# A change to a kernel

A Trainium2 kernel in raw Bass. Each change is traced through the code before it is run; then its result is given, and at the end why.

## The inputs

From the reference program:

~~~python
D_MODEL = 1024
BATCH = 1
SEQ = 256
DEPTH = 2
DEC_BATCH = 8
DEC_SEQ = 4
PAST_LEN = 1024
PAGE_SIZE = 128
N_A_LAYERS = DEPTH // 2
N_B_LAYERS = DEPTH - N_A_LAYERS
EPS = 1e-6
NEG = -1e30
CHUNK = 128
D_AV = 2 * D_MODEL
A_GROUPS = 8
A_GROUP_DIM = D_AV // A_GROUPS
HEAD_DIM = 64
WINDOWS = (128, 512, 2048)
DILATIONS = (1, 4, 16)
N_GROUPS_B = len(WINDOWS)
HPG = 4
N_HEADS_B = N_GROUPS_B * HPG
ATT_W = N_HEADS_B * HEAD_DIM
PEER_HEADS = 8
N_KEYS = 128
N_EXPERTS = N_KEYS * N_KEYS
D_QUERY = 256
D_HALF = D_QUERY // 2
PEER_TOPK = 16
PEER_BLOCK = 256
kernel_name = "yoco_gmlp_dilated_peer_step"
_drawn_inputs = setup_inputs
def setup_inputs(seed: int = 0) -> dict:
    key = jax.random.key(seed)
    ks = jax.random.split(key, 24)
    f32 = jnp.float32
    def nrm(k, shape, scale):
        return jax.random.normal(k, shape, f32) * scale
    def gain(k, shape):
        return 1.0 + 0.05 * jax.random.normal(k, shape, f32)
    lens = [min(w, PAST_LEN) for w in WINDOWS]
    return {
        'x_prompt': nrm(ks[0], (BATCH, SEQ, D_MODEL), 1.0),
        'x_sample': nrm(ks[1], (DEC_BATCH, DEC_SEQ, D_MODEL), 1.0),
        'cache_kv_w128': nrm(ks[2], (DEC_BATCH, lens[0], 2, HPG, HEAD_DIM), 1.0),
        'cache_kv_w512': nrm(ks[3], (DEC_BATCH, lens[1], 2, HPG, HEAD_DIM), 1.0),
        'cache_kv_w2048': nrm(ks[4], (DEC_BATCH, lens[2], 2, HPG, HEAD_DIM), 1.0),
        'a_norm': gain(ks[5], (N_A_LAYERS, D_MODEL)),
        'a_w_in': nrm(ks[6], (N_A_LAYERS, D_MODEL, 2 * D_AV), D_MODEL ** -0.5),
        'a_v_norm': gain(ks[7], (N_A_LAYERS, D_AV)),
        'a_w_s': nrm(ks[8], (N_A_LAYERS, A_GROUPS, CHUNK, CHUNK), 0.5 * CHUNK ** -0.5),
        'a_b_s': 1.0 + 0.1 * jax.random.normal(ks[9], (N_A_LAYERS, A_GROUPS, CHUNK), f32),
        'a_w_out': nrm(ks[10], (N_A_LAYERS, D_AV, D_MODEL), D_AV ** -0.5),
        'kv_norm': gain(ks[11], (D_MODEL,)),
        'w_kv': nrm(ks[12], (D_MODEL, 2 * ATT_W), D_MODEL ** -0.5),
        'b_norm': gain(ks[13], (N_B_LAYERS, D_MODEL)),
        'b_w_q': nrm(ks[14], (N_B_LAYERS, D_MODEL, ATT_W), D_MODEL ** -0.5),
        'b_w_o': nrm(ks[15], (N_B_LAYERS, ATT_W, D_MODEL), ATT_W ** -0.5),
        'ffn_norm': gain(ks[16], (DEPTH, D_MODEL)),
        'peer_w_q': nrm(ks[17], (DEPTH, D_MODEL, PEER_HEADS * D_QUERY), D_MODEL ** -0.5),
        'peer_sub_keys': nrm(ks[18], (DEPTH, 2, N_KEYS, D_HALF), D_HALF ** -0.5),
        'peer_u': nrm(ks[19], (DEPTH, N_EXPERTS, D_MODEL), D_MODEL ** -0.5),
        'peer_v': nrm(ks[20], (DEPTH, N_EXPERTS, D_MODEL), PEER_HEADS ** -0.5),
        'final_norm': gain(ks[21], (D_MODEL,)),
    }
def setup_inputs(seed=0):
    import zlib
    import numpy as np
    out = dict(_drawn_inputs(seed))
    spreads = {}
    factors = {'b_norm': 3.868}
    for name, (base, spread) in spreads.items():
        noise = np.random.default_rng([zlib.crc32(name.encode()), seed]).standard_normal(out[name].shape)
        drawn = base * np.exp(spread * noise) if base else spread * noise
        out[name] = __import__('jax').numpy.asarray(drawn.astype(out[name].dtype))
    for name, factor in factors.items():
        out[name] = (out[name] * factor).astype(out[name].dtype)
    return out
~~~

## The kernel

This version passes the check below. Parts that the changes do not touch are left out, as marked.

~~~python
from contextlib import ExitStack
import numpy as np
import concourse.bass as bass
from concourse import mybir
F32 = mybir.dt.float32
F16 = mybir.dt.float16
F32R = mybir.dt.float32r
U32 = mybir.dt.uint32
ACT = mybir.ActivationFunctionType
ALU = mybir.AluOpType
AXX = mybir.AxisListType.X
P = 128
D = 1024
DC = D // P
NPROMPT, NB, NS = 256, 8, 4
NSAMP = NB * NS
T = NPROMPT + NSAMP
TILES = [(0, 128), (128, 128), (256, 32)]
EPS = 1e-6
DAV = 2 * D
FC = DAV // P
AG = 8
HP = 16
PH = 8
SH = 2
TOP = 16
NK = 128
NQ = 4
EQ = NK // NQ
GT = 8
NGG = T // GT
NX = 4
GR = NGG // 2
WINDOWS_OF_GATES = [(0, 15), (3, 15), (0, 15), (0, 15)]
LEAD = 2
RH = 2
CREDIT = 3
GATE_PARTS = 2
GATE_SCALE = 2.0 ** 14
NG, HPG, HD = 3, 4, 64
WINDOWS = (128, 512, 2048)
DILS = (1, 4, 16)
NHB = NG * HPG
AW = NHB * HD
AC = AW // P
PAST = 1024
SLOPES = [float(np.float32(2.0 ** (-8.0 * (i + 1) / NHB))) for i in range(NHB)]
CK = [128, 128, 64]
CS = [1, 4, 4]
COFF = [0, 256, 1280]
KV = 2304
SCOLS = sum(CK) + NG * NSAMP
BLK = 2048
R = 4
HBLK = BLK // 2
HI_SLOTS, LO_SLOTS = 4, 2
HI_LEAD, LO_LEAD = 3, 2
SPLIT = 7 * EQ
CCHUNKS = [(0, 1), (1, 3), (3, 6), (6, 10), (10, 14), (14, 19), (19, 25), (25, 32)]
STAGES = [("up", 1, 0, None), ("down", 0, 1, (0, [0, 1, 2], {0: [3], 1: [4, 5], 2: [6], 3: [7]})),
# ... lines 61 to 63 left out
BIG = -3.0e38
TO_ACT = [("v", 12), ("u", FC), ("q0", HP), ("s0", 9), ("U0", NK),
          ("qb", AC), ("qn", 2), ("k", AC), ("vn", 9), ("sp", 2), ("pp", 20),
          ("q1", HP), ("s1", 9), ("U1", NK)]
TO_DVE = [("na", 1), ("gate", FC), ("wo", DC), ("n0", 1), ("e0", 3), ("V0", NQ * DC),
          ("nb", 1), ("qk", 48), ("sc", 3), ("ps", 24), ("ob", DC), ("n1", 1), ("e1", 3),
          ("V1", NQ * DC), ("nf", 1)]
def due(done, of, q):
    first, last = WINDOWS_OF_GATES[q]
    return min(GR, max(0, (16 * done - first * of) * GR // ((last - first) * of)))
def gated_after(q):
    out = {h: [] for h in range(EQ + 1)}
    for it in range(2):
        for s in range(128):
            for j in range(due(s, 128, q), due(s + 1, 128, q)):
                out[16 * it + s // 8 + 1].append(GR * it + j)
    return out
def share(k, of, n):
    return k * n // of
def starts(stages):
    at, out = 0, {}
    for name, n in stages:
        out[name] = at
        at += n
    return out
def build(nc, i, o):
    A0, D0 = starts(TO_ACT), starts(TO_DVE)
    with ExitStack() as ctx:
        def sem(name):
            return ctx.enter_context(nc.semaphore(name))
        cursor = {"at": (nc.sbuf_base + 31) // 32 * 32}
        def at_address(name, at, shape, dt=F32):
            return nc.alloc_sbuf_tensor_at(name, shape, dt, offset=at)
        def place(name, shape, dt=F32):
            at = cursor["at"]
            size = int(np.prod(shape[1:])) * (2 if dt == F16 else 4)
            cursor["at"] = at + (size + 31) // 32 * 32
            return at_address(name, at, shape, dt), at
        xT, _ = place("xT", [P, DC, T])
# ... lines 103 to 107 left out
        mid, mid_at = place("mid", [P, 3 * DAV])
# ... lines 109 to 116 left out
        stat, _ = place("stat", [P, 16])
        warm, _ = place("warm", [P, 8])
        halves, _ = place("halves", [P, 2, T], F16)
        parts, _ = place("parts", [P, GATE_PARTS, T], F16)
        iota_twice, _ = place("iota_twice", [P, NK, 2], F16)
        iota_top, _ = place("iota_top", [P, TOP])
        ident, _ = place("ident", [P, P])
        ident_r, _ = place("ident_r", [NSAMP, NSAMP], F32R)
        ones, _ = place("ones", [P, P])
        gains, _ = place("gains", [P, 6, DC])
        hots, hots_at = place("hots", [P, 1664])
        work = at_address("work", hots_at, [P, 5632])
        C_hi, shared_at = place("C_hi", [P, EQ, T], F32R)
        cursor["at"] = hots_at + 4 * 5632
        hT, _ = place("hT", [P, DC, T])
        rs, _ = place("rs", [P, 3, T])
        slots, slots_at = place("slots", [P, 3, T])
        q_lo = at_address("q_lo", slots_at, [NSAMP, AW], F32R)
        skT, _ = place("skT", [P, 2, 2, NK])
        sbias, _ = place("sbias", [P, SCOLS])
        q_hi, _ = place("q_hi", [NSAMP, AW], F32R)
        cursor["at"] = max(cursor["at"], shared_at + 4 * EQ * T)
        assert cursor["at"] <= nc.sbuf_usable_end
        ps = ctx.enter_context(nc.psum_tensor("ps", [P, 8, 512], F32))
        def view(t, at, *shape, parts=P):
            n = int(np.prod(shape))
            v = t[0:parts, at:at + n]
            if len(shape) == 1:
                return v
            names = "abcd"[:len(shape)]
            return v.rearrange(f"p ({' '.join(names)}) -> p {' '.join(names)}",
                               **{c: s for c, s in zip(names, shape)})
# ... lines 149 to 161 left out
        S = view(big, EQ * T, HP, NK)
# ... lines 163 to 178 left out
        C = view(big, 0, 2, EQ, T)
        aq = view(wide, 0, AC, T)
        ak = view(wide, AC * T, AC, T)
        Sk = view(wide, 2 * AC * T, NG, P)
        Ss = view(wide, 2 * AC * T + 384, SCOLS)
        av = view(mid, 0, 3, AW)
        dist = view(mid, 2304, NG, 2, 256)
        Pps = [view(mid, 3840, NG, 256), view(work, 0, NG, 256)]
        PpTs = [view(mid, 4608, 6, P), view(work, 768, 6, P)]
        PsT = view(mid, 5376, 6, P)
        Vc = view(big, 0, NB, KV)
        Kc = Vc
        prod = view(work, 0, 16, HD)
        hkv = view(work, 1536, DC, T)
        qn = slots[0:NSAMP].rearrange("p a b -> p (a b)")[:, 0:AW]
        landed = [sem(f"landed{r}") for r in range(R)]
# ... lines 195 to 197 left out
        act_full, act_free = sem("act_full"), sem("act_free")
        dve_full, dve_free = sem("dve_full"), sem("dve_free")
# ... lines 200 to 212 left out
        exp_in, exp_out = sem("exp_in"), sem("exp_out")
        slot_ready = sem("slot_ready")
        hot_ready = sem("hot_ready")
        gate_full, gate_free = sem("gate_full"), sem("gate_free")
        dstep = sem("dstep")
        q_parts = sem("q_parts")
        samples_full, samples_out = sem("samples_full"), sem("samples_out")
        vc_loaded, dist_loaded = sem("vc_loaded"), sem("dist_loaded")
        k_landed = [sem(f"k_landed{b}") for b in range(NB)]
        k_used = sem("k_used")
        sm_in, sm_exp, sm_out = sem("sm_in"), sem("sm_exp"), sem("sm_out")
        pp_in, pp_exp, pp_out = sem("pp_in"), sem("pp_exp"), sem("pp_out")
        moved = sem("moved")
# ... lines 226 to 259 left out
        def _(pool):
# ... lines 261 to 267 left out
            pool.dma_start(wsp, i["wsp"]).then_inc(mix_loaded, 16)
            pool.dma_start(wss[0:NSAMP], i["wss"]).then_inc(mix_loaded, 16)
            pool.dma_start(maskp, i["maskp"]).then_inc(mix_loaded, 16)
            pool.dma_start(masks[0:NSAMP], i["masks"]).then_inc(mix_loaded, 16)
            def early_lower_parts(e0):
                def ring_round(it):
                    for k in range(2 * R):
                        n = e0 + k
                        pool.wait_ge(ehi_made, n + 1 if it is None else it * (2 * R) + (n + 1))
                        if n >= LO_SLOTS or it is not None:
                            begun = n - LO_SLOTS + 2
                            pool.wait_ge(ehalves_begun, begun if it is None else it * (2 * R) + begun)
                        pool.tensor_tensor(ew_lo[:, k % LO_SLOTS, :], ring[:, k // 2, (k % 2) * HBLK:(k % 2 + 1) * HBLK],
                                           ew_hi[:, k % HI_SLOTS, :], ALU.subtract).then_inc(elo_made, 1)
# ... lines 282 to 291 left out
            def load_cache(dst, b, which, done):
                for g in range(NG):
                    n, s = CK[g], CS[g]
                    rows = cache[g][b].rearrange("(r s) k c -> r s k c", r=n)[:, 0:s, which, :]
                    d = dst[0:n, COFF[g]:COFF[g] + s * 256].rearrange("p (s c) -> p s c", s=s)
                    pool.dma_start(d, rows).then_inc(done, 16)
# ... lines 298 to 317 left out
        def _(pe):
            state = {"block": 0, "half": 0}
            def arrived(n, i4=None, rounds=0):
                want = 16 * (n // R + 1)
                pe.wait_ge(landed[n % R], want if i4 is None else i4 * (16 * rounds) + want)
                return n % R
            def act_bank(stage, k):
                if k < 4:
                    if A0[stage] > 0:
                        pe.wait_ge(act_free, A0[stage])
                else:
                    pe.wait_ge(act_free, A0[stage] + k - 3)
                return k % 4
            def dve_bank(stage, k):
                if k < 4:
                    if D0[stage] > 0:
                        pe.wait_ge(dve_free, D0[stage])
                else:
                    pe.wait_ge(dve_free, D0[stage] + k - 3)
                return 4 + k % 4
            def mean_square(stage, nth):
                b = dve_bank(stage, 0)
                for c in range(DC):
                    pe.wait_ge(squares, (nth - 1) * NX + c * NX // DC + 1)
                    last = pe.matmul(ps[:, b, 0:T], ones[:], hT[:, c, :], start=(c == 0), stop=(c == DC - 1))
                last.then_inc(dve_full, 1)
# ... lines 344 to 453 left out
                def gate_groups(q, done, of, it):
                    if q is None:
                        return
                    nth = layer * NQ + q
                    for j in range(due(done, of, q), due(done + 1, of, q)):
                        pe.wait_ge(hot_ready, it * GR + (nth * NGG + j + 1))
                        pe.wait_ge(gate_free, it * GR + (nth * NGG + j - 1 + CREDIT))
                        for t in range(GT):
                            for c in range(GATE_PARTS):
                                g = pe.matmul(ps[:, 6 + j % 2, t * EQ:(t + 1) * EQ], hot1[:, j % RH, t // 2, :, t % 2],
                                              hot2[:, j % RH, c, t // 2, :, t % 2], start=(c == 0), stop=(c == GATE_PARTS - 1))
                        g.then_inc(gate_full, 1)
# ... lines 466 to 482 left out
                def product(out, h, tile, hi, lo, start, stop):
                    at = slice(tile * P, (tile + 1) * P)
                    one = pe.matmul(out, w_hi[:, h % HI_SLOTS, at], hi, start=start, stop=False)
                    two = pe.matmul(out, w_hi[:, h % HI_SLOTS, at], lo, start=False, stop=False)
                    if tile == 0:
                        if h % 2 == 0:
                            one.then_inc(blocks_begun, 1)
                        two.then_inc(halves_begun, 1)
                    return pe.matmul(out, w_lo[:, h % (2 * R), at], hi, start=False, stop=stop)
# ... lines 492 to 548 left out
            def spread_queries(first, last_):
                for n in range(first, last_):
                    b_, g, pr = n // 6, n // 2 % 3, n % 2
                    b = dve_bank("qk", n)
                    for j in range(2):
                        tok = NS * b_ + 2 * pr + j
                        for k, part in enumerate((q_hi, q_lo)):
                            last = pe.matmul(ps[:, b, j * 256:(j + 1) * 256],
                                             ident_r[:, tok:tok + 1].broadcast_to((NSAMP, P)),
                                             part[:, g * 256:(g + 1) * 256], start=(k == 0), stop=(k == 1))
                    last.then_inc(dve_full, 1)
# ... lines 560 to 577 left out
            for fg in range(3):
# ... lines 579 to 589 left out
                state["block"] += 1
            pe.wait_ge(k_used, NB)
            b = dve_bank("sc", 0)
            at = 0
# ... lines 594 to 600 left out
                    for g in range(NG):
                        row = par * HD
                        last = pe.matmul(ps[32 * h:32 * h + 32, b, g * NSAMP:(g + 1) * NSAMP],
                                         aq[row:row + HD, 2 * g + h // 2, NPROMPT:T],
                                         ak[row:row + HD, 2 * g + h // 2, NPROMPT:T], start=True, stop=True)
                last.then_inc(dve_full, 1)
            def prompt_scores(u):
                h, m = u // 2, u % 2
                row = (h % 2) * HD
                for g in range(NG):
                    b = dve_bank("ps", 3 * u + g)
                    pe.matmul(ps[:, b, 0:P * (m + 1)], aq[row:row + HD, 2 * g + h // 2, m * P:(m + 1) * P],
                              ak[row:row + HD, 2 * g + h // 2, 0:P * (m + 1)],
                              start=True, stop=True).then_inc(dve_full, 1)
            prompt_scores(0)
            prompt_scores(1)
            pe.wait_ge(sm_out, 1)
            b = act_bank("sp", 0)
# ... lines 619 to 622 left out
            last.then_inc(act_full, 1)
            b = act_bank("sp", 1)
            for g in range(NG):
                last = pe.transpose(ps[0:NSAMP, b, g * P:(g + 1) * P], Ss[:, at:at + NSAMP], ident[:])
                at += NSAMP
            last.then_inc(act_full, 1)
            def sample_products():
                for g in range(NG):
                    for pr in range(2):
                        dst = ps[:, 3, (g * 2 + pr) * 64:(g * 2 + pr + 1) * 64]
                        dst3 = dst.rearrange("p (j t) -> p j t", j=2)
                        yield pe.matmul(dst, av[0:NSAMP, 2, g * 256 + pr * P:g * 256 + (pr + 1) * P],
                                        PsT[0:NSAMP, 3 + g, pr * 64:(pr + 1) * 64], start=True, stop=False,
                                        skip_group_check=True)
                        prob = PsT[0:CK[g], g, pr * 64:(pr + 1) * 64].rearrange("p (j t) -> p j t", j=2)
                        for b_ in range(NB):
                            for s in range(CS[g]):
                                w = NS // CS[g]
                                t0 = NS * b_ + s * w
                                at = COFF[g] + s * 256 + pr * P
                                yield pe.matmul(dst3[:, :, t0:t0 + w], Vc[0:CK[g], b_, at:at + P],
                                                prob[:, :, t0:t0 + w], start=False,
                                                stop=(b_ == NB - 1 and s == CS[g] - 1), skip_group_check=True)
            pe.wait_ge(act_free, A0["pp"])
            pe.wait_ge(vc_loaded, 16 * NG * NB)
            sample = sample_products()
            nsample = 2 * sum(1 + NB * s for s in CS)
            def sample_share(k):
                last = None
                for _ in range(share(k, 16, nsample), share(k + 1, 16, nsample)):
                    last = next(sample)
                return last
            def unit_bank(kk):
                if kk >= 3:
                    pe.wait_ge(act_free, A0["pp"] + kk - 2)
                return kk % 3
            kk = 0
            for u in range(8):
                h, m = u // 2, u % 2
                if u + 2 < 8:
                    prompt_scores(u + 2)
                sample_share(2 * u)
                pe.wait_ge(pp_out, u + 1)
                for half in range(m + 1):
                    b = unit_bank(kk)
                    kk += 1
                    for g in range(NG):
                        last = pe.transpose(ps[:, b, g * P:(g + 1) * P], Pps[m][:, g, half * P:(half + 1) * P], ident[:])
                    last.then_inc(act_full, 1)
                last = sample_share(2 * u + 1)
                if u == 7:
                    last.then_inc(samples_full, 1)
                pe.wait_ge(act_free, A0["pp"] + kk)
                b = unit_bank(kk)
                kk += 1
                row = (h % 2) * HD
                for g in range(NG):
                    f0 = g * 256 + h * HD
                    for half in range(m + 1):
                        last = pe.matmul(ps[row:row + HD, b, g * P:(g + 1) * P], av[:, half, f0:f0 + HD],
                                         PpTs[m][:, half * 3 + g, :], start=(half == 0), stop=(half == m))
                last.then_inc(act_full, 1)
            pe.wait_ge(act_free, A0["q1"])
            pe.wait_ge(samples_out, 1)
            for c in range(DC):
                b = dve_bank("ob", c)
# ... lines 689 to 704 left out
        def _(act):
            def full(stage, k):
                act.wait_ge(act_full, A0[stage] + k + 1)
                return k % 4
            def norm_part(nth):
                if nth > 1:
                    act.wait_ge(x_ready, nth - 1)
                for k in range(NX):
                    if nth == 1:
                        act.wait_ge(x_loaded[k], 16)
                    piece = slice(k * DC // NX, (k + 1) * DC // NX)
                    act.activation(hT[:, piece, :], xT[:, piece, :], ACT.Square).then_inc(squares, 1)
                act.activation(warm[:, nth - 1:nth], ones[:, 0:1], ACT.Sqrt)
                act.wait_ge(ms_ready, nth if nth == 1 else nth + 1)
                act.activation(rs[:, 1, :], rs[:, 0, :], ACT.Sqrt).then_inc(root_ready, 1)
            def early_upper(e0, k):
                bl = early_block[e0 // 16] + k // 2
                act.wait_ge(landed[bl % R], 16 * (bl // R + 1))
                if e0 + k >= HI_SLOTS:
                    act.wait_ge(ehalves_begun, e0 + k - HI_SLOTS + 2)
                act.activation(ew_hi[:, k % HI_SLOTS, :], ring[:, bl % R, (k % 2) * HBLK:(k % 2 + 1) * HBLK],
                               ACT.Copy).then_inc(ehi_made, 1)
            def early_outputs(stage, e0, dst, function, first=0, last=16):
                for c in range(first, last):
                    if c + HI_LEAD < 16:
                        early_upper(e0, c + HI_LEAD)
                    act.wait_ge(act_full, A0[stage] + c + 1)
                    act.activation(dst[:, c, :], ps[:, c % 4, 0:T], function).then_inc(act_free, 1)
            def early_h(chunks_before):
                for c in range(DC):
                    act.wait_ge(h_ready, chunks_before + c + 1)
                    act.activation(eh_hi[:, c, :], hT[:, c, :], ACT.Copy).then_inc(eh_hi_made, 1)
# ... lines 737 to 756 left out
            def peer(layer):
# ... lines 758 to 766 left out
                def upper_part(k, it=None, per=16):
                    n = layer * SPLIT + k
                    bl = block0 + k // 2
                    want = 16 * (bl // R + 1)
                    act.wait_ge(landed[bl % R], want if it is None else it * (2 * per) + want)
                    if n >= HI_SLOTS or it is not None:
                        begun = n - HI_SLOTS + 2
                        act.wait_ge(halves_begun, begun if it is None else it * per + begun)
                    act.activation(w_hi[:, k % HI_SLOTS, :], ring[:, bl % R, (k % 2) * HBLK:(k % 2 + 1) * HBLK],
                                   ACT.Copy).then_inc(hi_made, 1)
                def gates_applied(q):
                    act.wait_ge(gate_free, (layer * NQ + q + 1) * NGG + CREDIT)
                    if q:
                        act.wait_ge(dve_full, D0[f"V{layer}"] + q * DC)
                def upper_C(q, pieces):
                    for e0, e1 in pieces:
                        act.activation(C_hi[:, e0:e1, :], C[:, q % 2, e0:e1, :], ACT.Copy).then_inc(C_hi_made, 1)
# ... lines 784 to 786 left out
                    def step(h, it=None):
                        upper_part(k0 + h, it, 8)
                        act.wait_ge(act_full, u0 + h + 1 if it is None else it * 8 + (u0 + h + 1))
                        e = h if it is None else it * 8 + h
                        act.activation(C[:, q % 2, e, :], ps[:, h % 4, 0:T], ACT.Gelu_apprx_tanh).then_inc(act_free, 1)
# ... lines 792 to 819 left out
                for m in range(2):
                    for g4 in range(4):
                        b = full(f"s{layer}", 4 * m + g4)
                        act.activation(S2[:, m, g4 * 512:(g4 + 1) * 512], ps[:, b, :], ACT.Copy).then_inc(act_free, 1)
                b = full(f"s{layer}", 8)
                act.activation(Ssam.rearrange("p a b -> p (a b)"), ps[:, b, :], ACT.Copy).then_inc(act_free, 1)
                act.activation(h_hi[:], hT[:], ACT.Copy).then_inc(h_hi_made, 1)
                k0 = A0[f"U{layer}"]
                with act.Fori(0, EQ // 8) as it:
# ... lines 829 to 845 left out
            for c in range(AC):
                b = full("qb", c)
                act.activation(aq[:, c, :], ps[:, b, 0:T], ACT.Copy, scale=HD ** -0.5).then_inc(act_free, 1)
            act.activation(ident_r[:], ident[0:NSAMP, 0:NSAMP], ACT.Copy)
            for k in range(2):
                b = full("qn", k)
                act.activation(q_hi[:, k * 384:(k + 1) * 384], ps[0:NSAMP, b, 0:384], ACT.Copy)
                act.activation(qn[:, k * 384:(k + 1) * 384], ps[0:NSAMP, b, 0:384], ACT.Copy).then_inc(act_free, 1)
            for c in range(AC):
                b = full("k", c)
                act.activation(ak[:, c, :], ps[:, b, 0:T], ACT.Copy).then_inc(act_free, 1)
            for fg in range(3):
                for m, (t0, tn) in enumerate(TILES):
                    b = full("vn", 3 * fg + m)
                    act.activation(av[0:tn, m, fg * 256:(fg + 1) * 256], ps[0:tn, b, 0:256],
                                   ACT.Copy).then_inc(act_free, 1)
            act.wait_ge(sm_in, 1)
            act.activation(Ss, Ss, ACT.Exp, bias=stat[:, 9:10], accum_out=stat[:, 10:11]).then_inc(sm_exp, 1)
            def unit_exp(u):
                m = u % 2
                act.wait_ge(pp_in, u + 1)
                act.activation(Pps[m][:, :, 0:P * (m + 1)], Pps[m][:, :, 0:P * (m + 1)], ACT.Exp,
                               bias=stat[:, 11 + 2 * m:12 + 2 * m],
                               accum_out=stat[:, 12 + 2 * m:13 + 2 * m]).then_inc(pp_exp, 1)
            unit_exp(0)
            b = full("sp", 0)
            act.activation(PsT[:, 0:2, :].rearrange("p a b -> p (a b)"), ps[:, b, 0:256], ACT.Copy)
            act.activation(PsT[0:CK[2], 2, :], ps[0:CK[2], b, 256:384], ACT.Copy).then_inc(act_free, 1)
            b = full("sp", 1)
            act.activation(PsT[0:NSAMP, 3:6, :].rearrange("p a b -> p (a b)"), ps[0:NSAMP, b, 0:384],
                           ACT.Copy).then_inc(act_free, 1)
            kk = 0
            for u in range(8):
                h, m = u // 2, u % 2
                row = (h % 2) * HD
                if u + 1 < 8:
                    unit_exp(u + 1)
                for half in range(m + 1):
                    act.wait_ge(act_full, A0["pp"] + kk + 1)
                    act.activation(PpTs[m][:, 3 * half:3 * half + 3, :].rearrange("p a b -> p (a b)"),
                                   ps[:, kk % 3, 0:384], ACT.Copy).then_inc(act_free, 1)
                    kk += 1
                act.wait_ge(act_full, A0["pp"] + kk + 1)
                dst = hT[row:row + HD, :, m * P:(m + 1) * P]
                for g in range(NG):
                    last = act.activation(dst[:, 2 * g + h // 2, :], ps[row:row + HD, kk % 3, g * P:(g + 1) * P], ACT.Copy)
                last.then_inc(act_free, 1)
                kk += 1
            act.wait_ge(samples_full, 1)
            o3 = ps[:, 3, 0:384].rearrange("p (c j t) -> p c j t", c=AC, j=2)
            act.activation(hT[0:HD, 0:AC, NPROMPT:T], o3[0:HD, :, 0, :], ACT.Copy)
            act.activation(hT[HD:P, 0:AC, NPROMPT:T], o3[HD:P, :, 1, :], ACT.Copy).then_inc(samples_out, 1)
            peer(1)
            norm_part(5)
        @block.vector
        def _(dve):
            count = {"n": 0, "it": None, "per": 0}
            def step(ins):
                count["n"] += 1
                ins.then_inc(dstep, 1)
            def last_step():
                it = count["it"]
                dve.wait_ge(dstep, count["n"] if it is None else it * count["per"] + count["n"])
            def link(ins):
                step(ins)
                last_step()
            def loop(n, per, body):
                n0 = count["n"]
                with dve.Fori(0, n) as it:
                    count["it"], count["per"] = it, per
                    body(it)
                assert count["n"] == n0 + per, (count["n"] - n0, per)
                count["it"], count["n"] = None, n0 + n * per
            def full(stage, k):
                dve.wait_ge(dve_full, D0[stage] + k + 1)
                return 4 + k % 4
            def newton(r, ms, tmp):
                link(dve.tensor_tensor(tmp, r, r, ALU.mult))
                link(dve.tensor_tensor(tmp, tmp, ms, ALU.mult))
                link(dve.tensor_scalar(tmp, tmp, -0.5, 1.5, ALU.mult, ALU.add))
                link(dve.tensor_tensor(r, r, tmp, ALU.mult))
            def norm(stage, nth_root, gain, split=None):
                b = full(stage, 0)
                dve.tensor_scalar(rs[:, 0, :], ps[:, b, 0:T], 1.0 / D, EPS, ALU.mult, ALU.add).then_inc(dve_free, 1)
                dve.wait_ge(dve_free, D0[stage] + 1)
                dve.engine_nop().then_inc(ms_ready, 1)
                dve.wait_ge(root_ready, nth_root)
                link(dve.reciprocal(rs[:, 2, :], rs[:, 1, :]))
                newton(rs[:, 2, :], rs[:, 0, :], rs[:, 1, :])
                scaled(gain, split)
            def early_lower_h(before, c):
                dve.wait_ge(eh_hi_made, before + c + 1)
                dve.tensor_tensor(eh_lo[:, c, :], hT[:, c, :], eh_hi[:, c, :], ALU.subtract).then_inc(eh_lo_made, 1)
            def scaled(gain, split=None, out=hT):
                for c in range(DC):
                    if split is not None and c >= 2:
                        early_lower_h(split, c - 2)
                    dve.scalar_tensor_tensor(out=out[:, c, :], in0=xT[:, c, :], scalar=gains[:, gain, c:c + 1],
                                             in1=rs[:, 2, :], op0=ALU.mult, op1=ALU.mult).then_inc(h_ready, 1)
                if split is not None:
                    early_lower_h(split, DC - 2)
                    early_lower_h(split, DC - 1)
            def add_chunks(stage):
                for c in range(DC):
                    b = full(stage, c)
                    dve.tensor_tensor(xT[:, c, :], xT[:, c, :], ps[:, b, 0:T], ALU.add).then_inc(dve_free, 1)
                dve.wait_ge(dve_free, D0[stage] + DC)
                dve.engine_nop().then_inc(x_ready, 1)
            dve.memset(stat[:], 1.0).then_inc(moved, 1)
# ... lines 955 to 986 left out
            def peer(layer):
                norm(f"n{layer}", 3 + 2 * layer, 1 if layer == 0 else 4, split=(layer + 1) * DC)
                def take_wait():
                    dve.memset(stat[:, 15:16], 0.0)
# ... lines 991 to 1032 left out
                def route_prompt(m):
                    link(dve.tensor_copy(S.rearrange("p a b -> p (a b)").unsqueeze(1), S2[:, bass.ds(m, 1), :]))
                    route(m, S, PH)
# ... lines 1036 to 1052 left out
                def lower_part(n):
                    N = layer * SPLIT + n
                    dve.wait_ge(hi_made, N + 1)
                    dve.tensor_tensor(w_lo[:, n % (2 * R), :], ring[:, n // 2 % R, n % 2 * HBLK:(n % 2 + 1) * HBLK],
                                      w_hi[:, n % HI_SLOTS, :], ALU.subtract).then_inc(lo_made, 1)
# ... lines 1058 to 1089 left out
                def apply_gates(q, j):
                    dve.wait_ge(gate_full, (layer * NQ + q) * NGG + j + 1)
                    dst = C[:, q % 2, :, j * GT:(j + 1) * GT]
                    src = ps[:, 6 + j % 2, 0:GT * EQ].rearrange("p (t e) -> p e t", t=GT)
                    dve.scalar_tensor_tensor(out=dst, in0=src, scalar=1.0 / GATE_SCALE, in1=dst,
                                             op0=ALU.mult, op1=ALU.mult).then_inc(gate_free, 1)
                    if j + LEAD < NGG:
                        one_hot_group(q, j + LEAD)
                def lower_C(q, chunks):
                    for k in chunks:
                        e0, e1 = CCHUNKS[k]
                        dve.wait_ge(C_hi_made, (layer * NQ + q) * len(CCHUNKS) + k + 1)
                        dve.tensor_tensor(C_lo[:, q % 2, e0:e1, :], C[:, q % 2, e0:e1, :], C_hi[:, e0:e1, :],
                                          ALU.subtract).then_inc(C_lo_made, 1)
                def add_output(q, dc):
                    k = D0[f"V{layer}"] + q * DC + dc
                    dve.wait_ge(dve_full, k + 1)
                    dve.tensor_tensor(xT[:, dc, :], xT[:, dc, :], ps[:, 4 + dc % 2, 0:T], ALU.add).then_inc(dve_free, 1)
                for nth, (kind, q, gates, lows) in enumerate(STAGES):
                    if gates is not None:
                        for j in range(LEAD):
                            one_hot_group(gates, j)
                        dve.wait_ge(act_free, A0[f"U{layer}"] + (gates + 1) * EQ)
                        made = gated_after(gates)
                    if lows is not None:
# ... lines 1115 to 1126 left out
                    if gates is not None:
                        for j in made[EQ]:
                            apply_gates(gates, j)
                dve.wait_ge(dve_free, D0[f"V{layer}"] + NQ * DC)
                dve.engine_nop().then_inc(x_ready, 1)
            peer(0)
            norm("nb", 4, 3)
            scaled(2, out=hkv)
            dve.wait_ge(act_free, A0["k"])
            dve.tensor_tensor(q_lo[:], qn, q_hi[:], ALU.subtract).then_inc(q_parts, 1)
            for b_ in range(NB):
                dve.wait_ge(k_landed[b_], 16 * NG)
                for g in range(NG):
                    n = CK[g]
                    for pr in range(2):
                        b = full("qk", (b_ * NG + g) * 2 + pr)
                        if CS[g] == 1:
# ... lines 1144 to 1147 left out
                        dve.tensor_tensor(prod[0:n, 8 * pr:8 * pr + 8, :].rearrange("p (a h) e -> p a (h e)", a=2),
                                          keys, ps[0:n, b, :].rearrange("p (a b) -> p a b", a=2),
                                          ALU.mult).then_inc(dve_free, 1)
                    dve.wait_ge(dve_free, D0["qk"] + (b_ * NG + g) * 2 + 2)
                    out = Sk[0:n, g, :].rearrange("p (h t) -> p t h", h=HPG)[:, NS * b_:NS * b_ + NS, :]
                    last = dve.tensor_reduce(out, prod[0:n].rearrange("p (t h) e -> p t h e", h=HPG), AXX, ALU.add)
                    if g < NG - 1:
                        link(last)
                last.then_inc(k_used, 1)
                dve.wait_ge(k_used, b_ + 1)
            dve.wait_ge(sbias_loaded, 16)
            b = full("sc", 0)
            dve.tensor_tensor(Ss[:, 0:320], sbias[:, 0:320], ps[:, b, 0:320], ALU.add).then_inc(dve_free, 1)
            for par in range(2):
                b = full("sc", 1 + par)
                for h in (par, par + 2):
                    rows = slice(32 * h, 32 * h + 32)
                    last = dve.tensor_tensor(Ss[rows, 320:SCOLS], sbias[rows, 320:SCOLS], ps[rows, b, 0:96], ALU.add)
                last.then_inc(dve_free, 1)
            dve.wait_ge(dve_free, D0["ps"])
            link(dve.reduce_max(stat[:, 9:10], Ss, AXX))
            dve.tensor_scalar(stat[:, 9:10], stat[:, 9:10], -1.0, None, ALU.mult).then_inc(sm_in, 1)
            dve.wait_ge(sm_exp, 1)
            link(dve.reciprocal(stat[:, 10:11], stat[:, 10:11]))
            dve.tensor_scalar(Ss, Ss, stat[:, 10:11], None, ALU.mult).then_inc(sm_out, 1)
            dve.wait_ge(dist_loaded, 16)
            def unit_scores(u):
                h, m = u // 2, u % 2
                n = P * (m + 1)
                if u >= 2:
                    dve.wait_ge(act_free, A0["pp"] + sum(3 if w % 2 else 2 for w in range(u - 1)))
                for g in range(NG):
                    b = full("ps", 3 * u + g)
                    dve.scalar_tensor_tensor(out=Pps[m][:, g, 0:n], in0=dist[:, g, m, 0:n], scalar=SLOPES[g * HPG + h],
                                             in1=ps[:, b, 0:n], op0=ALU.mult, op1=ALU.add).then_inc(dve_free, 1)
                dve.wait_ge(dve_free, D0["ps"] + 3 * u + 3)
                top = stat[:, 11 + 2 * m:12 + 2 * m]
                link(dve.tensor_reduce(top, Pps[m][:, :, 0:n], mybir.AxisListType.XY, ALU.max))
                dve.tensor_scalar(top, top, -1.0, None, ALU.mult).then_inc(pp_in, 1)
            unit_scores(0)
            for u in range(8):
# ... lines 1189 to 1194 left out
                link(dve.reciprocal(total, total))
                dve.tensor_scalar(Pps[m][:, :, 0:n], Pps[m][:, :, 0:n], total, None, ALU.mult).then_inc(pp_out, 1)
            add_chunks("ob")
            peer(1)
            norm("nf", 6, 5)
def _lhs_blocks(w):
    m = w.shape[1] // 256
    return w.reshape(8, 128, m, 2, 128).transpose(2, 1, 3, 0, 4).reshape(m, 128, 2048)
def _constants():
    r = np.arange(128)
    out = {"ident": np.eye(128), "iota": np.tile(r, (128, 1)), "maskp": r[:, None] <= r[None, :]}
# ... lines 1206 to 1229 left out
def _layout(a):
# ... lines 1231 to 1241 left out
    i["wss"] = np.tile(ws[:, :4, :4].transpose(2, 0, 1), (8, 1, 8))
    i["bsp"] = a["a_b_s"][0]
    i["bss"] = np.tile(a["a_b_s"][0][:, :4], (1, 8))
# ... lines 1245 to 1258 left out
_OUTS = {"yT": (128, 8, 288), "a_v_prompt": (128, 2048), "a_v_sample": (32, 2048), "kT": (128, 6, 288),
         "v_prompt": (128, 2, 768), "v_sample": (32, 768)}
def kernel(**inputs):
# ... lines 1262 to 1265 left out
    ins = {k: nc.dram_tensor(f"in_{k}", v.shape, mybir.dt.from_np(v.dtype), kind="ExternalInput").ap()
           for k, v in laid.items()}
    outs = {k: nc.dram_tensor(f"out_{k}", s, F32, kind="ExternalOutput").ap() for k, s in _OUTS.items()}
# ... lines 1269 to 1280 left out
~~~

## The check

Each version is built for the chip and then run in the instruction-level simulator with its race detector on. The run must end, and the outputs must be finite and agree with the reference within bounds. A version can fail by a data race, a semaphore race, a deadlock, NaN or inf, wrong values, a read of memory that it has not written, or a refusal by the build. The simulator fills memory that was never written with NaN and refuses most reads of bytes that still belong to an earlier tile.

## Change 1, to the kernel above

~~~diff
--- before.py
+++ after.py
@@ -185,7 +185,10 @@
         dist = view(mid, 2304, NG, 2, 256)
         Pps = [view(mid, 3840, NG, 256), view(work, 0, NG, 256)]
         PpTs = [view(mid, 4608, 6, P), view(work, 768, 6, P)]
-        PsT = view(mid, 5376, 6, P)
+        PsM0 = view(work, 3840, NB, 4 * NS)
+        PsM = view(work, 3968, 2, NB, 64)
+        PsN = view(mid, 5376, NG, NB, 32)
+        sampled = view(work, 1536, 2 * NG, 256)
         Vc = view(big, 0, NB, KV)
         Kc = Vc
         prod = view(work, 0, 16, HD)
@@ -216,7 +219,9 @@
         gate_full, gate_free = sem("gate_full"), sem("gate_free")
         dstep = sem("dstep")
         q_parts = sem("q_parts")
-        samples_full, samples_out = sem("samples_full"), sem("samples_out")
+        samples_full, samples_moved = sem("samples_full"), sem("samples_moved")
+        samples_turned, samples_out = sem("samples_turned"), sem("samples_out")
+        masks_cleared = sem("masks_cleared")
         vc_loaded, dist_loaded = sem("vc_loaded"), sem("dist_loaded")
         k_landed = [sem(f"k_landed{b}") for b in range(NB)]
         k_used = sem("k_used")
@@ -608,8 +613,8 @@
                 h, m = u // 2, u % 2
                 row = (h % 2) * HD
                 for g in range(NG):
-                    b = dve_bank("ps", 3 * u + g)
-                    pe.matmul(ps[:, b, 0:P * (m + 1)], aq[row:row + HD, 2 * g + h // 2, m * P:(m + 1) * P],
+                    k = dve_bank("ps", 3 * u + g) - 4
+                    pe.matmul(ps[:, 4 + k // 2, k % 2 * 256:k % 2 * 256 + P * (m + 1)], aq[row:row + HD, 2 * g + h // 2, m * P:(m + 1) * P],
                               ak[row:row + HD, 2 * g + h // 2, 0:P * (m + 1)],
                               start=True, stop=True).then_inc(dve_full, 1)
             prompt_scores(0)
@@ -626,30 +631,30 @@
                 last = pe.transpose(ps[0:NSAMP, b, g * P:(g + 1) * P], Ss[:, at:at + NSAMP], ident[:])
                 at += NSAMP
             last.then_inc(act_full, 1)
+            def sample_place(half, g):
+                n = half * NG + g
+                return ps[:, (3, 6, 7)[n // 2], n % 2 * 256:n % 2 * 256 + 256]
             def sample_products():
-                for g in range(NG):
-                    for pr in range(2):
-                        dst = ps[:, 3, (g * 2 + pr) * 64:(g * 2 + pr + 1) * 64]
-                        dst3 = dst.rearrange("p (j t) -> p j t", j=2)
-                        yield pe.matmul(dst, av[0:NSAMP, 2, g * 256 + pr * P:g * 256 + (pr + 1) * P],
-                                        PsT[0:NSAMP, 3 + g, pr * 64:(pr + 1) * 64], start=True, stop=False,
-                                        skip_group_check=True)
-                        prob = PsT[0:CK[g], g, pr * 64:(pr + 1) * 64].rearrange("p (j t) -> p j t", j=2)
-                        for b_ in range(NB):
-                            for s in range(CS[g]):
-                                w = NS // CS[g]
-                                t0 = NS * b_ + s * w
-                                at = COFF[g] + s * 256 + pr * P
-                                yield pe.matmul(dst3[:, :, t0:t0 + w], Vc[0:CK[g], b_, at:at + P],
-                                                prob[:, :, t0:t0 + w], start=False,
-                                                stop=(b_ == NB - 1 and s == CS[g] - 1), skip_group_check=True)
+                for half in range(2):
+                    for g in range(NG):
+                        dst = sample_place(half, g)
+                        cols = slice(g * 256, (g + 1) * 256)
+                        yield pe.matmul(dst, PsN[0:NSAMP, g, 4 * half:4 * half + 4, :].rearrange("p b r -> p (b r)"),
+                                        av[0:NSAMP, 2, cols], start=True, stop=False, skip_group_check=True)
+                        for s in range(CS[g]):
+                            at = COFF[g] + s * 256
+                            for k in range(4):
+                                b_ = 4 * half + k
+                                prob = PsM0[:, b_, :] if g == 0 else PsM[0:CK[g], g - 1, b_, 15 * s:15 * s + 16]
+                                yield pe.matmul(dst[32 * k:32 * k + 16], prob, Vc[0:CK[g], b_, at:at + 256],
+                                                start=False, stop=(s == CS[g] - 1), skip_group_check=True)
             pe.wait_ge(act_free, A0["pp"])
             pe.wait_ge(vc_loaded, 16 * NG * NB)
             sample = sample_products()
-            nsample = 2 * sum(1 + NB * s for s in CS)
+            nsample = sum(2 + NB * s for s in CS)
             def sample_share(k):
                 last = None
-                for _ in range(share(k, 16, nsample), share(k + 1, 16, nsample)):
+                for _ in range(share(k, 12, nsample), share(k + 1, 12, nsample)):
                     last = next(sample)
                 return last
             def unit_bank(kk):
@@ -661,7 +666,8 @@
                 h, m = u // 2, u % 2
                 if u + 2 < 8:
                     prompt_scores(u + 2)
-                sample_share(2 * u)
+                if u < 6:
+                    sample_share(2 * u)
                 pe.wait_ge(pp_out, u + 1)
                 for half in range(m + 1):
                     b = unit_bank(kk)
@@ -669,9 +675,18 @@
                     for g in range(NG):
                         last = pe.transpose(ps[:, b, g * P:(g + 1) * P], Pps[m][:, g, half * P:(half + 1) * P], ident[:])
                     last.then_inc(act_full, 1)
-                last = sample_share(2 * u + 1)
-                if u == 7:
+                if u < 6:
+                    last = sample_share(2 * u + 1)
+                if u == 5:
                     last.then_inc(samples_full, 1)
+                if u == 6:
+                    pe.wait_ge(samples_moved, 1)
+                    for half in range(2):
+                        for g in range(NG):
+                            for pr in range(2):
+                                last = pe.transpose(sample_place(half, g)[:, pr * P:(pr + 1) * P],
+                                                    sampled[:, half * NG + g, pr * P:(pr + 1) * P], ident[:])
+                    last.then_inc(samples_turned, 1)
                 pe.wait_ge(act_free, A0["pp"] + kk)
                 b = unit_bank(kk)
                 kk += 1
@@ -869,11 +884,22 @@
                                accum_out=stat[:, 12 + 2 * m:13 + 2 * m]).then_inc(pp_exp, 1)
             unit_exp(0)
             b = full("sp", 0)
-            act.activation(PsT[:, 0:2, :].rearrange("p a b -> p (a b)"), ps[:, b, 0:256], ACT.Copy)
-            act.activation(PsT[0:CK[2], 2, :], ps[0:CK[2], b, 256:384], ACT.Copy).then_inc(act_free, 1)
+            act.wait_ge(masks_cleared, 2)
+            for g in range(NG):
+                n = CK[g]
+                turned = ps[0:n, b, g * P:(g + 1) * P].rearrange("p (h b t) -> p b t h", h=4, b=NB)
+                if g == 0:
+                    dst = PsM0.rearrange("p b (h t) -> p b t h", h=4)
+                else:
+                    dst = PsM[0:n, g - 1].rearrange("p b (s h t) -> p b s h t", s=NS, h=4)[:, :, :, :, 0]
+                last = act.activation(dst, turned, ACT.Copy)
+            last.then_inc(act_free, 1)
             b = full("sp", 1)
-            act.activation(PsT[0:NSAMP, 3:6, :].rearrange("p a b -> p (a b)"), ps[0:NSAMP, b, 0:384],
-                           ACT.Copy).then_inc(act_free, 1)
+            for g in range(NG):
+                last = act.activation(PsN[0:NSAMP, g, :, 0:16].rearrange("p b (h t) -> p b t h", h=4),
+                                      ps[0:NSAMP, b, g * P:(g + 1) * P].rearrange("p (h b t) -> p b t h", h=4, b=NB),
+                                      ACT.Copy)
+            last.then_inc(act_free, 1)
             kk = 0
             for u in range(8):
                 h, m = u // 2, u % 2
@@ -891,10 +917,25 @@
                     last = act.activation(dst[:, 2 * g + h // 2, :], ps[row:row + HD, kk % 3, g * P:(g + 1) * P], ACT.Copy)
                 last.then_inc(act_free, 1)
                 kk += 1
-            act.wait_ge(samples_full, 1)
-            o3 = ps[:, 3, 0:384].rearrange("p (c j t) -> p c j t", c=AC, j=2)
-            act.activation(hT[0:HD, 0:AC, NPROMPT:T], o3[0:HD, :, 0, :], ACT.Copy)
-            act.activation(hT[HD:P, 0:AC, NPROMPT:T], o3[HD:P, :, 1, :], ACT.Copy).then_inc(samples_out, 1)
+                if u == 5:
+                    act.wait_ge(samples_full, 1)
+                    for k, bank in enumerate((3, 6, 7)):
+                        last = act.activation(sampled[:, 2 * k:2 * k + 2, :].rearrange("p a b -> p (a b)"), ps[:, bank, :],
+                                              ACT.Copy)
+                    last.then_inc(samples_moved, 1)
+                if u == 6:
+                    act.wait_ge(samples_turned, 1)
+                    for n in range(2 * NG):
+                        half, g = n // NG, n % NG
+                        for pr in range(2):
+                            turned = ps[:, (3, 6, 7)[n // 2], n % 2 * 256 + pr * P:n % 2 * 256 + (pr + 1) * P].rearrange(
+                                "p (b r) -> p b r", b=4)
+                            for j in range(2):
+                                rows, at = slice(j * HD, (j + 1) * HD), NS * (2 * pr + j)
+                                last = act.activation(
+                                    hT[rows, 2 * g + pr, NPROMPT + 16 * half:NPROMPT + 16 * half + 16].rearrange(
+                                        "p (b t) -> p b t", b=4), turned[rows, :, at:at + NS], ACT.Copy)
+                    last.then_inc(samples_out, 1)
             peer(1)
             norm_part(5)
         @block.vector
@@ -1134,6 +1175,8 @@
             scaled(2, out=hkv)
             dve.wait_ge(act_free, A0["k"])
             dve.tensor_tensor(q_lo[:], qn, q_hi[:], ALU.subtract).then_inc(q_parts, 1)
+            dve.memset(work[:, 3968:3968 + 1024], 0.0).then_inc(masks_cleared, 1)
+            dve.memset(mid[0:NSAMP, 5376:5376 + 768], 0.0).then_inc(masks_cleared, 1)
             for b_ in range(NB):
                 dve.wait_ge(k_landed[b_], 16 * NG)
                 for g in range(NG):
@@ -1177,9 +1220,9 @@
                 if u >= 2:
                     dve.wait_ge(act_free, A0["pp"] + sum(3 if w % 2 else 2 for w in range(u - 1)))
                 for g in range(NG):
-                    b = full("ps", 3 * u + g)
+                    k = full("ps", 3 * u + g) - 4
                     dve.scalar_tensor_tensor(out=Pps[m][:, g, 0:n], in0=dist[:, g, m, 0:n], scalar=SLOPES[g * HPG + h],
-                                             in1=ps[:, b, 0:n], op0=ALU.mult, op1=ALU.add).then_inc(dve_free, 1)
+                                             in1=ps[:, 4 + k // 2, k % 2 * 256:k % 2 * 256 + n], op0=ALU.mult, op1=ALU.add).then_inc(dve_free, 1)
                 dve.wait_ge(dve_free, D0["ps"] + 3 * u + 3)
                 top = stat[:, 11 + 2 * m:12 + 2 * m]
                 link(dve.tensor_reduce(top, Pps[m][:, :, 0:n], mybir.AxisListType.XY, ALU.max))
~~~

### Trace

1. Hunks in order.
- Views: `PsT` gives way to `PsM0` (`work` 3840..3967), `PsM` (`work` 3968..4991), `PsN` (`mid` 5376..6143), `sampled` (`work` 1536..3071).
- Semaphores: `samples_moved`, `samples_turned`, `masks_cleared` are new.
- PE `prompt_scores`: slot k = n % 4 goes to bank `4 + k // 2`, columns `k % 2 * 256`; the waits of `dve_bank` stay.
- PE `sample_products`: six 256-column places in banks 3, 6, 7; outputs at partitions `32 * k`; `nsample` over 12 shares.
- PE unit loop: shares for u < 6, `samples_full` at u = 5, twelve transposes at u = 6.
- ACT "sp": strided copies into `PsM0`, `PsM`, `PsN` behind `masks_cleared`.
- ACT unit loop: banks 3, 6, 7 to `sampled` at u = 5, turned data to `hT` at u = 6.
- DVE: two memsets on `work` and `mid`.
- DVE `unit_scores`: reads the half-bank slots in banks 4 and 5.

2. Do the views fit and stay apart? `work` is 5632 columns; `PsM` ends at 3968 + 2·8·64 = 4992. `PsN` ends at 5376 + 768 = 6144 = 3·`DAV`. `hkv` spans 1536..3839, so `PsM0` and `PsM` start past it. `prod` (0..1023), `Pps[1]` (0..767) and `PpTs[1]` (768..1535) lie below `sampled`. `sampled` overlaps `hkv`. ACT writes it at u = 5, after its own `full("vn", ...)` waits, and the PE projections that increment those counts come before. The PE readers of `hkv` are left out. No new allocation is made.

3. Are the memsets ordered? They follow `peer(0)` on DVE, which ends with `dve.wait_ge(dve_free, D0[f"V{layer}"] + NQ * DC)`. That wait comes after every DVE add that was gated on PE's last products. ACT waits on `masks_cleared, 2` before its copies, and only two increments exist, so the value is unambiguous. PE reaches `PsM` and `PsN` through `pe.wait_ge(act_free, A0["pp"])`, which follows both "sp" increments. `PsM0` gets no memset: its copy covers 128 partitions × 8·4·4 columns, all of it. For g = 2 only rows 0..63 of `PsM[:, 1]` are read, and these are cleared and written.

4. Index check of `PsM`. The copy puts (s, h) at column 16s + 4h. The window `15 * s:15 * s + 16` holds it at local index 4h + s.
- s = 0: columns 0, 4, 8, 12.
- s = 1: window 15..30, values at 16, 20, 24, 28; the s = 0 values lie below 15.
- s = 3: window 45..60, values at 48..60; column 44 is outside.

Row 4h + t matches the `(h t)` layout of `PsN` and `PsM0`. Count: 10 + 34 + 34 = 78 = 2·(5 + 17 + 17), which equals `nsample`, and twelve shares end at 78.

5. Does `start=True` of a neighbour break a group? Places n = 0, 1 share bank 3, n = 2, 3 bank 6, n = 4, 5 bank 7. The Trainium skill, "PSUM — Partial Sum Buffer", states that a first matmul clears the written-bits of the whole bank on its quadrants but leaves the data. The generator finishes one place before it opens the next, so only finished sums lose their bits. Each opening matmul writes all 128 partitions. In banks 4 and 5 every matmul is a single one with `start=True, stop=True`. Values survive.

6. Half-bank slots: who keeps PE and DVE off one bank? `D0["ps"]` = d. Slot map:
- n = 0: bank 4, low half
- n = 1: bank 4, high half
- n = 2: bank 5, low half
- n = 3: bank 5, high half
- n = 4: bank 4, low half again

For n < 4 PE waits only for `dve_free >= d`. DVE's read n = 0 waits on `dve_full >= d + 1`, which matmul 0 alone meets. Matmul 1 then writes bank 4, columns 256..383, on partitions 0..127. It does not wait for DVE's read of bank 4, columns 0..127, and that read does not wait for it. In time the first read comes late, because DVE first runs `reduce_max`, waits on `sm_exp` and scales `Ss`. No semaphore expresses that order.

7. Steady state. For n ≥ 4 PE waits on `dve_free >= d + n - 3`, meaning read n − 4 is done.
- n = 4: released when read 0 completes. It writes bank 4, low half. At that same moment DVE's next instruction is read 1 from bank 4, high half, whose `dve_full >= d + 2` has long been met. The two start together.
- n = 5: released by read 1, writes bank 4 while DVE reads slot 2 in bank 5. These do not collide.
- n = 6 (u = 2, g = 0): needs read 2, writes bank 5 low, and is unordered with read 3 in bank 5 high.
- n = 12: needs read 8 only; read 9 is in bank 4 as well.
- n = 22, the last even one: needs read 18; read 19 shares bank 5.

The same PSUM page states that a TensorE write and a VectorE read on one bank × quadrant collide even on disjoint columns, and that guarding must go by bank, not by address. All 128 partitions are involved on both sides. Before the change slot k owned bank 4 + k, so `k - 3` guarded a whole bank. Now it guards half of one. This is a PSUM bank conflict, and the pair (matmul 4, read 1) is unordered on every schedule.

8. Banks 6 and 7 for the samples. Their last earlier DVE use is "sc" n = 2 in bank 6, done by `dve_free >= d`, which PE has already waited on. Bank 3 is outside `kk % 3`. ACT reads banks 3, 6, 7 behind `samples_full`. PE's transposes wait on `samples_moved`, and ACT's reads of them wait on `samples_turned`. The "ob" stage reuses banks 4..7 behind `pe.wait_ge(samples_out, 1)`. Each link is held by a wait.

9. Row tiles. The K = 32 `PsN` matmul and the K = 64 or 128 cache matmuls all start at partition 0. The score matmuls start at `row` 0 or 64. From n = 5 (u = 1, row 0) to n = 8 (u = 2, row 64) both use bank 4, but n = 8 waits only for read 4, not read 5. The row change at n = 6 lands in bank 5, whose last write, n = 3, is row 0 and is not covered by read 2. `pe.wait_ge(act_free, A0["pp"])` still orders both pairs: ACT's "sp" copies wait for transposes that PE issues after matmul 5.

10. Deadlock? At u = 5 ACT waits on `samples_full` after its unit work; PE increments it before the u = 5 output matmuls. At u = 6 PE waits on `samples_moved` after issuing the u = 6 transposes; ACT gives it at the end of its u = 5 trip, which needs nothing later from PE. `unit_exp(6)` is issued at the start of u = 5, so `pp_out >= 7` is reachable. No cycle forms.

11. Legality. Output partitions 0, 32, 64, 96 are the column-tile positions that the Trainium skill, "TensorE: Matmul & The Clock Gate", allows. Widths are 256 or less. ACT patterns have three free dims. All PSUM data is fp32. The final copy takes rows `j * HD`, columns 32b + 4(2pr + j) + t, so head 2pr + j lands in chunk `2 * g + pr` as before.

12. Weighing. Layouts, counts, clears and the new semaphore chain hold up in steps 2 to 5, 8 and 10. The fault of steps 6 and 7 is structural: PE writes and DVE reads one bank × quadrant with only a half-bank guard, starting in `prompt_scores(0)` and `prompt_scores(1)`. The run is expected to stop on a PSUM bank conflict in banks 4 and 5.

Verdict before the run: it fails with a data race (chance of passing: 14 in 100).

### Result

The version failed with a data race.

~~~text
PsumBankConflict: PSUM bank conflict (core 0): DVE READ(ps) and the earlier PE WRITE(ps) both use PSUM bank 4, partitions 0-31, and nothing orders them: the earlier instruction is PE instruction #9449 and engine DVE is only synchronized with PE instructions through #9448.
Prior Instruction I-8019 :  PE Matmult wait:S[dve_free]>=113 out=[dt.float32@ps_set+2304:[[4096, 128], [1, 128]]] in=[dt.float32@wide_52_set+2304:[[4608, 64], [1, 128]], dt.float32@wide_52_set+576:[[4608, 64], [1, 128]]] start_tensor_calc=True stop_tensor_calc=True tile_size=(64, 128) tile_position=(0, 0)  update:S[dve_full]++1
Current Instruction I-19080 : DVE TensorScalarPtr wait:S[dve_full]>=114 out=[dt.float32@mid_55_set+3840:[[6144, 128], [1, 128]]] in=[dt.float32@mid_55_set+2304:[[6144, 128], [1, 128]], 0.6299605369567871, dt.float32@ps_set+2048:[[4096, 128], [1, 128]]] op0=AluOpType.mult reverse0=False op1=AluOpType.add reverse1=False apply_transpose=False is_tensor_scalar_addr=False is_scalar_tensor_tensor=True is_tensor_tensor_scan=False negate_second_output=False  update:S[dve_free]++1
~~~

## Trying a fix

Steps 6 and 7 found this fault: bank 4, PE #9449 (matmul 1, `+2304`) against DVE's read 0 (`+2048`), which waits only for 114. Whole-bank ownership per unit would do; one score per bank in banks 4 and 5 would stall `prompt_scores(2)`, which here precedes unit 0's transposes. This also orders step 9's row changes.

~~~diff
--- before.py
+++ after.py
@@ -613,7 +613,7 @@
                 h, m = u // 2, u % 2
                 row = (h % 2) * HD
+                pe.wait_ge(dve_free, D0["ps"] + 3 * u)
                 for g in range(NG):
-                    k = dve_bank("ps", 3 * u + g) - 4
-                    pe.matmul(ps[:, 4 + k // 2, k % 2 * 256:k % 2 * 256 + P * (m + 1)], aq[row:row + HD, 2 * g + h // 2, m * P:(m + 1) * P],
+                    pe.matmul(ps[:, 4 + g // 2, g % 2 * 256:g % 2 * 256 + P * (m + 1)], aq[row:row + HD, 2 * g + h // 2, m * P:(m + 1) * P],
                               ak[row:row + HD, 2 * g + h // 2, 0:P * (m + 1)],
                               start=True, stop=True).then_inc(dve_full, 1)
@@ -1220,8 +1220,8 @@
                 if u >= 2:
                     dve.wait_ge(act_free, A0["pp"] + sum(3 if w % 2 else 2 for w in range(u - 1)))
+                dve.wait_ge(dve_full, D0["ps"] + 3 * u + NG)
                 for g in range(NG):
-                    k = full("ps", 3 * u + g) - 4
                     dve.scalar_tensor_tensor(out=Pps[m][:, g, 0:n], in0=dist[:, g, m, 0:n], scalar=SLOPES[g * HPG + h],
-                                             in1=ps[:, 4 + k // 2, k % 2 * 256:k % 2 * 256 + n], op0=ALU.mult, op1=ALU.add).then_inc(dve_free, 1)
+                                             in1=ps[:, 4 + g // 2, g % 2 * 256:g % 2 * 256 + n], op0=ALU.mult, op1=ALU.add).then_inc(dve_free, 1)
                 dve.wait_ge(dve_free, D0["ps"] + 3 * u + 3)
                 top = stat[:, 11 + 2 * m:12 + 2 * m]
~~~

PE writes a unit's three scores only after all reads of earlier units, and DVE reads only after all three writes. The counts stay. The new risk is a deadlock: `prompt_scores(u + 2)` needs the reads of unit u + 1, which wait only for ACT's work through unit u - 1, so no cycle is seen. The left-out head of DVE's loop and faults hidden in the sample path remain uncertain, but success is likelier. Chance of passing: 82 in 100.

The patched version passed the check.

The run bears out order and counts, on no chip. The patch cures the fault and keeps banks 6 and 7 for the samples. It gives up overlap: PE's scores of unit u + 1 wait for every read of unit u, and reads in bank 4 wait for the matmul in bank 5 too. The forecast's "wait only for ACT's work" is false: those reads also wait on `dve_full`. It left DVE's left-out loop head open.

## Why change 1 failed

The rule comes from the Trainium skill, "PSUM — Partial Sum Buffer": a TensorE write and a VectorE read must be kept apart per bank × quadrant, even on disjoint columns. Before the change slot k owned bank 4 + k, so PE's wait for the read four slots back and DVE's wait for its own matmul guarded a whole bank.

A chip could be harmed: the page reports status 1004 and wrong reads on overlap, likely at matmul 4 against read 1 (not run).

The trace in hindsight. Step 6 decided it, naming the reported pair. Step 7 supplied the rule but stressed matmul 4 against read 1, which the run never reported; its n = 5 line omits that matmul 5 is also unordered with read 4 in bank 4. Step 2 rested on left-out readers of `hkv`; the patched version keeps `sampled` there, and its run found no conflict. It also keeps the sample chain of steps 8 and 10 and passed with it. The row changes of step 9 are ordered in the patched version too: each unit's matmuls wait for the reads of all earlier units, which follow those units' matmuls.

To carry over. When PSUM slots that each owned a bank are packed two to a bank, recheck both the writer's and the reader's waits against every access to that bank × quadrant, not only the slot's own columns, starting with the first trips.
